# A change to a kernel

A Trainium2 kernel in raw Bass for eight cores. Each change is traced through the code before it is run; then its result is given, and at the end why.

## The inputs

From the reference program:

~~~python
D_MODEL = 1024
BATCH = 4
SEQ = 4096
DEPTH = 2
CHUNK = 64
CONV_WIDTH = 3
D_CONV = 1024
D_GMLP = 1024
GMLP_BLOCK = 128
N_GROUPS_GMLP = 8
D_POOL = 1024
POOL_WINDOWS = (2, 4, 8, 16)
POOL_GROUP = D_POOL // len(POOL_WINDOWS)
N_BRANCHES = 3
D_FF = 2816
D_IN = 3 * D_CONV + 2 * D_GMLP + D_POOL + N_BRANCHES * D_MODEL
ALPHA = (2 * DEPTH) ** 0.25
BETA = (8 * DEPTH) ** -0.25
LN_EPS = 1e-5
kernel_name = "hybrid_conv_gmlp_pool_deepnorm_adaln"
def setup_inputs(seed: int = 0) -> dict:
    key = jax.random.key(seed)
    ks = jax.random.split(key, 26)
    f32 = jnp.float32
    def nrm(k, shape, s):
        return jax.random.normal(k, shape, f32) * s
    L = DEPTH
    w_in_scale = D_MODEL ** -0.5
    return {
        "x": nrm(ks[0], (BATCH, SEQ, D_MODEL), 1.0),
        "c": nrm(ks[1], (BATCH, D_MODEL), 1.0),
        "w_ada": nrm(ks[2], (L, D_MODEL, 6 * D_MODEL), 0.5 * D_MODEL ** -0.5),
        "b_ada": nrm(ks[3], (L, 6 * D_MODEL), 0.02),
        "w_in": nrm(ks[4], (L, D_MODEL, D_IN), w_in_scale),
        "b_in": nrm(ks[5], (L, D_IN), 0.01),
        "conv_a": nrm(ks[6], (L, CONV_WIDTH, D_CONV), 0.5),
        "w_a_out": nrm(ks[7], (L, D_CONV, D_MODEL), D_CONV ** -0.5),
        "ln_v_g": 1.0 + nrm(ks[8], (L, D_GMLP), 0.02),
        "ln_v_b": nrm(ks[9], (L, D_GMLP), 0.02),
        "w_spatial": nrm(ks[10], (L, N_GROUPS_GMLP, GMLP_BLOCK, GMLP_BLOCK), 0.5 * GMLP_BLOCK ** -0.5),
        "b_spatial": 1.0 + nrm(ks[11], (L, N_GROUPS_GMLP, GMLP_BLOCK), 0.02),
        "w_b_out": nrm(ks[12], (L, D_GMLP, D_MODEL), D_GMLP ** -0.5),
        "w_pool": nrm(ks[13], (L, len(POOL_WINDOWS), POOL_GROUP, POOL_GROUP), POOL_GROUP ** -0.5),
        "pool_scale": 1.0 + nrm(ks[14], (L, D_POOL), 0.02),
        "w_o": nrm(ks[15], (L, D_MODEL, D_MODEL), BETA * D_MODEL ** -0.5),
        "ln1_g": 1.0 + nrm(ks[16], (L, D_MODEL), 0.02),
        "ln1_b": nrm(ks[17], (L, D_MODEL), 0.02),
        "w_up": nrm(ks[18], (L, D_MODEL, 2 * D_FF), w_in_scale),
        "b_up": nrm(ks[19], (L, 2 * D_FF), 0.01),
        "conv_ffn": nrm(ks[20], (L, CONV_WIDTH, D_FF), 0.5),
        "conv_ffn_b": nrm(ks[21], (L, D_FF), 0.01),
        "w_down": nrm(ks[22], (L, D_FF, D_MODEL), BETA * D_FF ** -0.5),
        "ln2_g": 1.0 + nrm(ks[23], (L, D_MODEL), 0.02),
        "ln2_b": nrm(ks[24], (L, D_MODEL), 0.02),
    }
~~~

## The kernel

This version passes the check below. Parts that the changes do not touch are left out, as marked.

~~~python
import numpy as np
from contextlib import ExitStack
import concourse.bass as bass
import concourse.mybir as mybir
from concourse.bass_utils import run_bass_kernel_spmd
F32 = mybir.dt.float32
BF16 = mybir.dt.bfloat16
AF = mybir.ActivationFunctionType
ALU = mybir.AluOpType
D = 1024
SEQ = 4096
NBATCH = 4
DEPTH = 2
DFF = 2816
NFC = DFF // 128
ALPHA = (2 * DEPTH) ** 0.25
EPS = 1e-5
POOL_W = (2, 4, 8, 16)
PAIRS = (3, 2, 1, 0)
TT = 1152
TOK_IN = 2 * TT
W0 = 1088
W1 = 1041
TOK0 = 128
HEAD = 1920
TOK_OUT = TT - TOK0 + W1
LEAD = 16
ROWE = 1168
SEGE = 400
NW = 9
NROW = 5
NSEG = 10
NLN = 4
SLOT = 2048
HIST = 108
PE_START = 42.0
SQ_ON_VECTOR = tuple(range(24))
ONES_MIX = 5
ONES_FFN = 1
ONES_END = 3
V_BIN = 0
V_BADA = 72
V_CONVA = 120
# ... lines 44 to 47 left out
V_BUP = 176
V_CONVF = 220
V_CONVFB = 286
V_LNVG = 308
V_LNVB = 316
NV = 324
# ... lines 54 to 56 left out
    def chunk(mat, cc, nk=8):
        for k in range(nk):
            blocks.append((mat, k, cc))
    def close():
        assert len(blocks) % 16 == 0
        for i in range(0, len(blocks), 16):
            plan.append(("B", blocks[i:i + 16]))
        del blocks[:]
# ... lines 65 to 94 left out
PLAN = slot_plan()
NPLAN = len(PLAN)
WIDE_AT = next(i for i, _s in enumerate(PLAN) if _s[0] == "B" and _s[1][0][0] == "w_o")
WHERE = {}
# ... lines 99 to 104 left out
CUTS = {(0, 0): [(TOK0 - 2, 508), (508, 854), (854, TT)], (1, 0): [(TOK0, 508), (508, 854), (854, TT)],
        (0, 1): [(0, 364), (364, 726), (726, W0)], (1, 1): [(0, 364), (364, 726), (726, W1)]}
ORDER = [(0, 0), (1, 0), (0, 1), (1, 1)]
XB = [(HIST, 508), (508, 854), (854, TT), (0, HIST)]
XC = CUTS[0, 1]
SPARE = NW + NROW
H0_SPLIT = 6
def is_own(l, run):
    return l == 0 and run == 0
def ffn_cuts(l, run):
    cuts = list(CUTS[l, run])
    if is_own(l, run):
        cuts[0] = (TOK0, cuts[0][1])
    return cuts
def stretches_of(l, run):
    c0 = CUTS[l, run][0][0]
    if c0 >= 128:
        return [(c0, 512), (512, 896), (896, TT)]
    return [(c0, 384), (384, 768), (768, CUTS[l, run][2][1])]
def v_blocks(l, run):
    return list(range(CUTS[l, run][0][0] // 128, 9))
def mix_steps(l, run):
    steps = [("A", c, s) for c, s in ((0, 0), (1, 0), (0, 1), (1, 1), (2, 0), (2, 1), (3, 0), (3, 1), (0, 2), (1, 2), (2, 2), (3, 2))]
    vb = v_blocks(l, run)
    for n, (c, s) in enumerate([(c, s) for c in range(4, 8) for s in range(3)]):
        if n < len(vb):
            steps.append(("V", vb[n], 0))
        steps.append(("A", c, s))
    return steps
NB = 7
SKEW = 2
UP_ORDER = [(c, s) for s in range(3) for c in range(NB)] + [(c, s) for c in range(NB, NFC) for s in range(3)]
WO_GROUPS = ((0, 1, 2, 3), (4, 5), (6, 7))
WO_LATE = (0, 1)
WO_EARLY = (2, 3, 4, 5, 6, 7)
def norm_number(kind, l, run, s):
    return ORDER.index((l, run)) * 6 + (3 if kind == "f" else 0) + s
def slot_places():
# ... lines 143 to 146 left out
    place, nth, before = {}, {}, {}
    count = 0
    for l, run in ORDER:
# ... lines 150 to 161 left out
PLACE, NTH, BEFORE = slot_places()
def last_in_row(r, l, run):
    at = ORDER.index((l, run))
    mine = [k for k in PLACE if PLACE[k] == NW + r and ORDER.index(k[:2]) < at]
    return max(mine, key=lambda k: (ORDER.index(k[:2]), k[2])) if mine else None
def slot_done(l, run, i):
    kind = PLAN[i]
# ... lines 169 to 188 left out
class Log:
    def __init__(self, nc, es):
        self.nc = nc
        self.es = es
        self.sem = {}
        self.n = {}
        self.at = {}
        self.clock = {}
        self.bank = {}
        self.dry = True
    def tick(self, name, key, step):
        if name not in self.sem:
            self.sem[name] = self.es.enter_context(self.nc.semaphore("s_" + name))
        self.n[name] = self.n.get(name, 0) + step
        self.at[(name,) + key] = self.n[name]
        return self.sem[name], step
    def sig(self, name, *key):
        return self.tick(name, key, 1)
    def land(self, name, *key):
        return self.tick(name, key, 16)
    def value(self, name, key):
        if self.dry:
            return self.at.get((name,) + key, 0)
        return self.at[(name,) + key]
    def again(self):
        self.n = {}
        self.dry = False
class Side:
    def __init__(self, e, log):
        self.e = e
        self.log = log
        self.past = {}
    def wait_ge(self, name, *key):
        v = self.log.value(name, key)
        if v > self.past.get(name, 0):
            self.past[name] = v
            self.e.wait_ge(self.log.sem[name], v)
class Quiet:
    def then_inc(self, sem, step):
        return self
    def wait_ge(self, sem, value):
        return self
    def matmul(self, *a, **k):
        return self
    def activation(self, *a, **k):
        return self
    def tensor_tensor(self, *a, **k):
        return self
    def tensor_scalar(self, *a, **k):
        return self
    def scalar_tensor_tensor(self, *a, **k):
        return self
    def tensor_copy(self, *a, **k):
        return self
    def memset(self, *a, **k):
        return self
    def bn_stats(self, *a, **k):
        return self
    def bn_aggr(self, *a, **k):
        return self
    def dma_start(self, *a, **k):
        return self
class Ring:
    def __init__(self, places):
        self.places = places
        self.n = 0
        self.by = []
        self.of = {}
    def take(self, key, freed_by):
        i = self.n
        self.n += 1
        self.by.append(freed_by)
        self.of[key] = self.places[i % len(self.places)]
        was = self.by[i - len(self.places)] if i >= len(self.places) else None
        return self.of[key], was
# ... lines 264 to 276 left out
def build_program():
    nc = bass.Bass("TRN2", target_bir_lowering=False)
    es = ExitStack()
    with es:
        def din(name, shape):
            return nc.dram_tensor(name, list(shape), F32, kind="ExternalInput").ap()
# ... lines 283 to 294 left out
        y = nc.dram_tensor("y", [128, 8, TOK_OUT], F32, kind="ExternalOutput").ap()
        def sb(name, shape, dt):
            return es.enter_context(nc.sbuf_tensor(name, list(shape), dt))
        xT = sb("xT", [128, 8, TT], F32)
# ... lines 299 to 302 left out
        segs = sb("segs", [128, NSEG, SEGE], F32)
# ... lines 304 to 312 left out
        ones = sb("ones_s", [128, 128], BF16)
# ... lines 314 to 321 left out
        PS = es.enter_context(nc.psum_tensor("PS", [128, 8, 512], F32))
# ... lines 323 to 330 left out
        log = Log(nc, es)
        def T(*key):
            return log.clock[key]
        def V(l, col, n=1):
            return vecs[:, l, col:col + n]
        def slot(l, run, i):
            p = PLACE[l, run, i]
            if p == SPARE:
                return spare
            ap = wsl[:, p, :] if p < NW else rows[:, p - NW, 0:SLOT // 2]
            return ap.bitcast(BF16)
        def bank(*key):
            return PS[:, log.bank.get(key, 0), :]
        def prod_row(c):
            return rows[:, 0, :] if c == 3 else lent[c % 4 % 3]
        def h_ready(e, kind, l, run, s, k):
            if kind == "m" and is_own(l, run):
                if s == 1:
                    e.wait_ge("hv", k)
                elif s == 0 and k >= H0_SPLIT:
                    e.wait_ge("h0v", s, k)
                else:
                    e.wait_ge("h0", s, k)
            elif kind == "m" and l == 0:
                e.wait_ge("hn", k)
            elif kind == "m":
                e.wait_ge("h", norm_number("f", l - 1, run, s), k)
            else:
                e.wait_ge("h", norm_number("m", l, run, s), k)
        def norm_span(num):
            l, run = ORDER[num // 6]
            kind, s = ("f", num % 3) if num % 6 >= 3 else ("m", num % 3)
            lo, hi = (ffn_cuts(l, run) if kind == "f" else CUTS[l, run])[s]
            return kind, l, run, s, lo, hi
        def norm_sums(num):
            kind, _l, _run, _s, lo, hi = norm_span(num)
            plane = fS if kind == "f" else hT
            return plane[:, 0, lo:hi], plane[:, 1, lo:hi]
        def norm_bufs(num):
            return lns[:, 2 * (num % 2), :], lns[:, 2 * (num % 2) + 1, :]
        LASTNORM = 23
        def squares_on(num):
            return "rqv" if num in SQ_ON_VECTOR else "rq"
        def norm_time(num):
            kind, l, run, s = norm_span(num)[:4]
            return max(T("on", num, 1), T("po" if kind == "m" else "dn", l, run, 7, s) + 2.3)
        def units_of(l, run):
            return [(c, s) for c, s in UP_ORDER]
        def tensor_program(e):
            p = Side(e, log)
            now = [PE_START]
            banks = Ring(list(range(8)))
            ones_next = []
            def take(key, freed_by):
                b, was = banks.take(key, freed_by)
                log.bank[key] = b
                return b, was
            def mm(out, lhsT, rhs, start, stop, n):
                now[0] += n / 2400.0 + 0.0025
                return p.e.matmul(out, lhsT, rhs, start=start, stop=stop)
            def end(ins, name, *key):
                ins.then_inc(*log.sig(name, *key))
                log.clock[(name,) + key] = now[0]
            def norm_ones(num):
                lo, hi = norm_span(num)[4:]
                ss, sq = norm_sums(num)
                for q, src in enumerate((ss, sq)):
                    b, was = take(("on", num, q), ("msq", num) if q == 0 else ("var", num))
                    p.wait_ge(*was)
                    p.wait_ge("rs" if q == 0 else squares_on(num), num, 7)
                    end(mm(PS[:, b, 0:hi - lo], ones[:], src, True, True, hi - lo), "on", num, q)
            def group_done():
                for it in list(ones_next):
                    it[1] -= 1
                    if it[1] <= 0:
                        ones_next.remove(it)
                        norm_ones(it[0])
            def proj(l, run, name, key, freed_by, mat, cc, src, lo, hi, ready, nk=8):
                b, was = take((name,) + key, freed_by)
                if was is not None:
                    p.wait_ge(*was)
                for k in range(nk):
                    i, q = WHERE[mat, k, cc]
                    p.wait_ge("w%d" % PLACE[l, run, i], l, run, i)
                    ready(k)
                    ins = mm(PS[:, b, 0:hi - lo], slot(l, run, i)[:, q * 128:(q + 1) * 128], src[:, k, lo:hi], k == 0, k == nk - 1, hi - lo)
                end(ins, name, *key)
                group_done()
            def mixing(l, run):
                g = (l, run)
                parts = CUTS[g]
                own = is_own(l, run)
                def ready(s):
                    return lambda k: h_ready(p, "m", l, run, s, k)
                def ready_all(k):
                    for s in range(3):
                        h_ready(p, "m", l, run, s, k)
                def spatial_rows():
                    for hh in range(2):
                        b, was = take(("bs",) + g + (hh,), ("bsb",) + g + (hh,))
                        p.wait_ge(*was)
                        p.wait_ge("wz", l)
                        p.wait_ge("ones")
                        end(mm(PS[:, b, 0:512], ones[:], wsT[:, l, 4 * hh:4 * hh + 4, :].rearrange("p a b -> p (a b)"), True, True, 512), "bs", l, run, hh)
                for kind, a, s in mix_steps(l, run):
# ... lines 436 to 465 left out
                def branch(jp, jj, br, s):
# ... lines 467 to 470 left out
                    if br == 0:
                        proj(l, run, "py", key, ("gy",) + key, "w_a_out", j, preA, lo, hi, lambda k: p.wait_ge("preA", l, run, k, s))
                    elif br == 1:
                        proj(l, run, "py", key, ("gy",) + key, "w_b_out", j, preB, lo, hi, lambda k: p.wait_ge("preB", l, run, 7, 2))
                    else:
                        b, was = take(("py",) + key, ("gy",) + key)
                        p.wait_ge(*was)
                        p.wait_ge("wpl", l, run, 7)
                        p.wait_ge("dt", l, run, jp, s, 0)
                        p.wait_ge("dt", l, run, jp, s, 1)
                        d = segs[:, 5 + s, :].bitcast(BF16)
                        for kc in range(2):
# ... lines 483 to 523 left out
                def up_gate(c, s):
                    lo, hi = parts[s]
                    proj(l, run, "ug", g + (c, s), ("f",) + g + (c, s), "w_up", NFC + c, hT, lo, hi, lambda k: h_ready(p, "f", l, run, s, k))
# ... lines 527 to 529 left out
                    def ready(k, s=s):
                        if s > 0:
                            h_ready(p, "f", l, run, s - 1, k)
                        h_ready(p, "f", l, run, s, k)
# ... lines 534 to 549 left out
        def ada_times(l, kind):
            if kind == "m":
                ks = list(range(16, 40))
                t0, t1 = T("py", l, 0, 2 * PAIRS[0], 2, 0), T("py", l, 0, 2 * PAIRS[-2] + 1, 2, 2) - 4.0
                return [((l, k), t0 + (n + 0.5) * (t1 - t0) / len(ks)) for n, k in enumerate(ks)]
            ks = [(l, k) for k in range(40, 48)] + ([(1, k) for k in range(16)] if l == 0 else [])
            t0, t1 = T("ua", l, 0, 2, 0) + 6.0, T("ug", l, 0, 17, 2)
            return [(k, t0 + (n + 0.5) * (t1 - t0) / len(ks)) for n, k in enumerate(ks)]
        def ada_rows():
            out = []
            for l in range(DEPTH):
                for kind in ("m", "f"):
                    for n, (key, t) in enumerate(ada_times(l, kind)):
                        r = (2, 3, 4)[n % 3] if kind == "m" else (0, 1, 2)[n % 3]
                        if n >= 3:
                            was = ("asum",) + ada_times(l, kind)[n - 3][0]
                        elif kind == "m":
                            was = ("bsfree", l, 0) if r == 2 else ("wpl", l, 0, 3 if r == 3 else 7)
                        else:
                            was = ("dt", l, 0, 0, 2, 1) if r < 2 else ("asum",) + ada_times(l, "m")[-1 - (23 - 0) % 3][0]
                        out.append((key, t, r, was))
            return out
        FIRST_ADA = [i // 2 + (8 if i % 2 == 0 else 0) for i in range(16)]
        def first_row(i):
            if i < 13:
                return big[:, i * 2 * D:(i + 1) * 2 * D].bitcast(F32)
            return rows[:, i - 13, 0:D]
        def scalar_program(e):
            a = Side(e, log)
            zx_ring, cv_ring = Ring([0, 1]), Ring([2, 3, 4])
            u_ring = Ring([8, 9])
            acc_ring, th_ring = Ring([0, 1, 2]), Ring([3, 4])
            sq_ring = Ring([8, 9])
            a_ring, fcv_ring = Ring([0, 1, 2]), Ring([3, 4, 5, 6, 7])
            def take(ring, name, key, freed_by):
                i, was = ring.take((name,) + key, freed_by)
                log.bank[("seg", name) + key] = i
                if was is not None:
                    a.wait_ge(*was)
                return segs[:, i, :]
            def act(out, in_, func, bias=0.0, scale=1.0):
                return a.e.activation(out=out, in_=in_, func=func, bias=bias, scale=scale)
            def start():
                yield 0.0
                a.wait_ge("crow")
                act(crow[:], crow[:], AF.Silu).then_inc(*log.sig("csilu"))
                for i, k in enumerate(FIRST_ADA):
                    w = first_row(i)
                    a.wait_ge("dot", 0, k)
                    a.e.activation(out=w, in_=w, func=AF.Identity, bias=0.0, scale=1.0, accum_out=ada[:, 0, k:k + 1]).then_inc(*log.sig("asum", 0, k))
                    if i >= 11:
                        h0(0, i - 11)
                for c in range(5, H0_SPLIT):
                    h0(0, c)
            def h0(s, c):
                lo, hi = XB[s]
                a.wait_ge("x0_%d" % s)
                a.wait_ge("der0", c)
                act(hT[:, c, lo:hi], xT[:, c, lo:hi], AF.Identity, bias=der[:, 0, 1, c:c + 1], scale=der[:, 0, 0, c:c + 1]).then_inc(*log.sig("h0", s, c))
            def h0_later(s):
                for c in range(8):
                    yield T("zb", 0, 0, 1, 0) + (4.0 if s == 2 else 20.0) + 0.5 * c
                    h0(s, c)
            def step_a(l, run, c, s):
# ... lines 614 to 620 left out
                a.wait_ge("zx", *key)
                act(zx[:, 0:hi - e0], bank("zx", *key)[:, 0:hi - e0], AF.Identity, bias=V(l, V_BIN + 16 + c)).then_inc(*log.sig("zxs", *key))
                yield T("zc", *key) + 0.8
                cv = take(cv_ring, "cv", key, ("preA",) + key)
                a.wait_ge("prod", *key)
                act(cv[:, 0:hi - lo], prod_row(c)[:, at + lo:at + hi], AF.Identity, scale=V(l, V_CONVA + 16 + c)).then_inc(*log.sig("cv", *key))
            def step_v(l, run, b):
                r = rows[:, 3 + b % 2, :]
                for hf in range(2):
                    yield T("v", l, run, b, hf) + 0.9
                    a.wait_ge("vb", l, run, b, hf)
                    g = r[:, hf * 512:(hf + 1) * 512]
                    act(g, g, AF.Gelu_apprx_tanh).then_inc(*log.sig("gl", l, run, b, hf))
            def step_u(l, run, gg, t):
                lo, hi = stretches_of(l, run)[t]
                key = (l, run, gg, t)
                yield T("pu", *key) + 0.1
                u = take(u_ring, "u", key, ("preB",) + key)
                a.wait_ge("pu", *key)
                act(u[:, 0:hi - lo], bank("pu", *key)[:, 0:hi - lo], AF.Gelu_apprx_tanh, bias=V(l, V_BIN + 24 + gg)).then_inc(*log.sig("u", *key))
            def step_q(l, run, c, s):
                g = (l, run)
# ... lines 643 to 646 left out
                if s == 0:
                    if c // 2 == PAIRS[0]:
                        a.wait_ge("wpl", l, run, 7)
                    else:
                        a.wait_ge("dt", l, run, c // 2 + 1, 2, 1)
                a.wait_ge("pz", l, run, c, s)
                act(rows[:, c % 2, at + e0:at + hi], bank("pz", l, run, c, s)[:, 0:hi - e0], AF.Identity, bias=V(l, V_BIN + 40 + c)).then_inc(*log.sig("q", l, run, c, s))
            def step_th(l, run, j, br, s):
                lo, hi = CUTS[l, run][s]
# ... lines 656 to 664 left out
                a.wait_ge("gate", *key)
                act(th[:, 0:n], bank("gate", *key)[:, 0:n], AF.Tanh, bias=hb[:, l, br * 8 + j:br * 8 + j + 1], scale=0.5).then_inc(*log.sig("th", *key))
            def pair_residuals(l, run, jp):
                t = T("py", l, run, 2 * jp + 1, 2, 2)
                cs = [2 * jp, 2 * jp + 1] + ([2 * PAIRS[-1], 2 * PAIRS[-1] + 1] if jp == PAIRS[-2] else [])
                for n, (c, s) in enumerate([(c, s) for c in cs for s in range(3)]):
                    yield t - 14.0 + 0.9 * n
                    lo, hi = CUTS[l, run][s]
                    x = xT[:, c, lo:hi]
                    if l == 0 and run == 0:
                        h_ready(a, "m", l, run, s, c)
                        if s == 0:
                            a.wait_ge("h0", 3, c)
                        act(x, x, AF.Identity, bias=0.0, scale=ALPHA).then_inc(*log.sig("res1", l, run, c, s))
                    elif l == 0:
                        a.wait_ge("x1_%d" % s)
                        act(x, x, AF.Identity, bias=0.0, scale=ALPHA).then_inc(*log.sig("res1", l, run, c, s))
                    else:
                        a.wait_ge("h", norm_number("f", l - 1, run, s), c)
                        act(x, x, AF.Identity, bias=der[:, l - 1, 7, c:c + 1], scale=der[:, l - 1, 6, c:c + 1]).then_inc(*log.sig("res1", l, run, c, s))
            def squares(num):
                kind, l, run, s, lo, hi = norm_span(num)
                n = hi - lo
                name, of = ("po", "resm") if kind == "m" else ("dn", "resf")
                rq = norm_bufs(num)[1]
                for j in range(8):
                    yield T(name, l, run, j, s) + 0.8
                    if j == 0:
                        if num >= 2:
                            a.wait_ge("xn", num - 2, 7)
                        a.wait_ge(of, l, run, 0, s)
                        act(rq[:, 0:n], xT[:, 0, lo:hi], AF.Square).then_inc(*log.sig("sq", num, 0))
                        continue
                    sq = take(sq_ring, "sq", (num, j), (squares_on(num), num, j))
                    a.wait_ge(of, l, run, j, s)
                    act(sq[:, 0:n], xT[:, j, lo:hi], AF.Square).then_inc(*log.sig("sq", num, j))
                    if num == LASTNORM and j == 5:
                        act(warm[:, 0:1], epsc[:, 0:1], AF.Ln)
            def norm(num):
                kind, l, run, s, lo, hi = norm_span(num)
                n = hi - lo
                rq = norm_bufs(num)[1][:, 0:n]
                rs = norm_bufs(num)[0][:, 0:n]
                t = norm_time(num)
                yield t + 0.1
                a.wait_ge("on", num, 0)
                act(rs, bank("on", num, 0)[:, 0:n], AF.Identity, scale=1.0 / D).then_inc(*log.sig("mean", num))
                a.wait_ge(squares_on(num), num, 7)
                act(rq, bank("on", num, 0)[:, 0:n], AF.Square, scale=1.0 / D).then_inc(*log.sig("msq", num))
                yield t + 2.0
                a.wait_ge("var", num)
                act(rq, rq, AF.Ln, bias=epsc[:, 0:1], scale=1.0).then_inc(*log.sig("ln", num))
                a.wait_ge("ln", num)
                act(rq, rq, AF.Exp, bias=0.0, scale=-0.5).then_inc(*log.sig("rstd", num))
                for c in range(8):
                    yield t + 7.0 + 0.6 * c
                    x = xT[:, c, lo:hi]
                    if kind == "f" and l == DEPTH - 1:
                        a.wait_ge("xn", num, c | 1)
                        act(x, x, AF.Identity, bias=V(l, V_LN2B + c), scale=V(l, V_LN2G + c)).then_inc(*log.sig("fin", run, s, c))
                        continue
                    dl, dc = (l, 2) if kind == "m" else (l + 1, 0)
                    if c == 0:
                        a.wait_ge("der2" if kind == "m" else "der1", dl)
                    a.wait_ge("xn", num, c | 1)
                    act(hT[:, c, lo:hi], x, AF.Identity, bias=der[:, dl, dc + 1, c:c + 1], scale=der[:, dl, dc, c:c + 1]).then_inc(*log.sig("h", num, c))
            def up_a(l, run, c, s):
                g = (l, run)
                lo, hi = ffn_cuts(l, run)[s]
                n = hi - lo
                own = is_own(l, run)
                e0 = lo if s == 0 and not own else lo - 2
                key = g + (c, s)
                yield T("ua", *key) + 0.1
                if c == 0 and s == 0:
                    a.wait_ge("mbf", l, run, 1, 2)
                av = take(a_ring, "af", key, ("fc2",) + key)
                a.wait_ge("ua", *key)
                act(av[:, 2 - (lo - e0):2 + n], bank("ua", *key)[:, 0:hi - e0], AF.Identity, bias=V(l, V_BUP + c)).then_inc(*log.sig("af", *key))
                yield T("ua", *key) + 0.9
                cv = take(fcv_ring, "fcv", key, ("f",) + key)
                a.wait_ge("af", *key)
                act(cv[:, 0:n], av[:, 2:2 + n], AF.Identity, bias=0.0, scale=V(l, V_CONVF + 2 * NFC + c)).then_inc(*log.sig("fcv", *key))
                yield T("ua", *key) + 4.4
                a.wait_ge("fc2", *key)
                act(cv[:, 0:n], cv[:, 0:n], AF.Gelu_apprx_tanh, bias=V(l, V_CONVFB + c)).then_inc(*log.sig("fg", *key))
            def ffn_residuals(l, run):
                for cc in range(8):
                    c, s = UP_ORDER[24 + 4 * cc]
                    t = T("ua", l, run, c, s)
                    for n, (lo, hi) in enumerate(ffn_cuts(l, run)):
                        yield t + 1.5 + 2.4 * n
                        a.wait_ge("h", norm_number("m", l, run, n), cc)
                        x = xT[:, cc, lo:hi]
                        act(x, x, AF.Identity, bias=der[:, l, 5, cc:cc + 1], scale=der[:, l, 4, cc:cc + 1]).then_inc(*log.sig("res2", l, run, cc, n))
            def ada_sum(key, t, r):
                l, k = key
                yield t + 3.4
                w = rows[:, r, 0:D]
                a.wait_ge("dot", l, k)
                a.e.activation(out=w, in_=w, func=AF.Identity, bias=0.0, scale=1.0, accum_out=ada[:, l, k:k + 1]).then_inc(*log.sig("asum", l, k))
            def next_h0():
                t = T("ug", 1, 0, 21, 2)
                for c in range(8):
                    yield t + 3.0 + 6.0 * c
                    a.wait_ge("ug", 1, 0, 21, 2)
                    a.wait_ge("row%d" % (c % 3), "x", c)
                    act(hT[:, c, :], rows[:, c % 3, 0:TT], AF.Identity, bias=der[:, 0, 1, c:c + 1], scale=der[:, 0, 0, c:c + 1]).then_inc(*log.sig("hn", c))
            chains = [start(), h0_later(2), h0_later(3), next_h0()]
            for key, t, r, _was in ada_rows():
# ... lines 775 to 788 left out
        def vector_program(e):
            v = Side(e, log)
            mx_ring = Ring([5, 6, 7])
            def seg(*key):
                return segs[:, log.bank.get(("seg",) + key, 0), :]
            def tt(out, in0, in1, op):
                return v.e.tensor_tensor(out=out, in0=in0, in1=in1, op=op)
            def stt(out, in0, s, in1, op0, op1):
                return v.e.scalar_tensor_tensor(out=out, in0=in0, scalar=s, in1=in1, op0=op0, op1=op1)
            def ts(out, in0, s1, op0, s2=None, op1=None):
                if op1 is None:
                    return v.e.tensor_scalar(out=out, in0=in0, scalar1=s1, scalar2=None, op0=op0)
                return v.e.tensor_scalar(out=out, in0=in0, scalar1=s1, scalar2=s2, op0=op0, op1=op1)
            def cp(out, in_):
                return v.e.tensor_copy(out=out, in_=in_)
            def first_scale(c):
                v.wait_ge("vecs")
                v.wait_ge("asum", 0, c)
                stt(der[:, 0, 0, c:c + 1], ada[:, 0, 8 + c:9 + c], 1.0, V(0, V_BADA + 8 + c), ALU.add, ALU.add)
                tt(der[:, 0, 1, c:c + 1], ada[:, 0, c:c + 1], V(0, V_BADA + c), ALU.add).then_inc(*log.sig("der0", c))
            def start():
                yield 0.0
                v.e.memset(mhalf[:], -0.5).then_inc(*log.sig("mhalf"))
                v.e.memset(ones[:], 1.0).then_inc(*log.sig("ones"))
                v.e.memset(epsc[:], EPS).then_inc(*log.sig("epsc"))
                for i, k in enumerate(FIRST_ADA):
# ... lines 815 to 821 left out
                for c in range(H0_SPLIT, 8):
                    lo, hi = XB[0]
                    v.wait_ge("x0_0")
                    v.wait_ge("der0", c)
                    ts(hT[:, c, lo:hi], xT[:, c, lo:hi], der[:, 0, 0, c:c + 1], ALU.mult, der[:, 0, 1, c:c + 1], ALU.add).then_inc(*log.sig("h0v", 0, c))
                for l in range(DEPTH):
                    ts(der[:, l, 4, :], V(l, V_LN1G, 8), ALPHA, ALU.mult)
# ... lines 829 to 832 left out
            def h0_second():
                for c in range(8):
                    yield PE_START + 2.0 + 0.4 * c
                    lo, hi = XB[1]
                    v.wait_ge("x0_1")
                    v.wait_ge("der0", c)
                    ts(hT[:, c, lo:hi], xT[:, c, lo:hi], der[:, 0, 0, c:c + 1], ALU.mult, der[:, 0, 1, c:c + 1], ALU.add).then_inc(*log.sig("hv", c))
            def spatial_zero(l):
                yield T("bs", 0, 0, 0) + (20.0 if l else -3.0)
                v.wait_ge("wsT%d" % l)
                v.e.memset(wsT[64:128, l, :, 0:64], 0.0).then_inc(*log.sig("wz", l))
            def step_a(l, run, c, s):
# ... lines 845 to 873 left out
                cv = seg("cv", *key)
                v.wait_ge("cv", *key)
                if s == 0 and not own:
                    v.wait_ge("pc", *key)
                v.wait_ge("prod", *key)
                stt(cv[:, 0:m], row[:, at + lo - 1:at + hi - 1], V(l, V_CONVA + 8 + c), cv[:, 0:m], ALU.mult, ALU.add).then_inc(*log.sig("cv1", *key))
                yield T("zc", *key) + 2.8
                v.wait_ge("cv1", *key)
                stt(cv[:, 0:m], row[:, at + lo - 2:at + hi - 2], V(l, V_CONVA + c), cv[:, 0:m], ALU.mult, ALU.add).then_inc(*log.sig("cv2", *key))
                if s == 2 and first:
                    cp(prodcar[:, l, c, :], row[:, at + TT - 2:at + TT]).then_inc(*log.sig("pcar", l, c))
                yield max(T("zc", *key) + 3.6, T("zb", *key) + 0.1)
                v.wait_ge("cv2", *key)
                v.wait_ge("zb", *key)
                stt(preA[:, c, lo:hi], bank("zb", *key)[:, 0:m], V(l, V_BIN + c), cv[:, 0:m], ALU.add, ALU.mult).then_inc(*log.sig("preA", *key))
            def step_v(l, run, b):
                gv = rows[:, 3 + b % 2, :]
# ... lines 891 to 912 left out
            def bias_rows(l, run):
                for hh in range(2):
                    yield T("bs", l, run, hh) + 0.2
                    v.wait_ge("row2", "bsb", l, run)
                    v.wait_ge("bs", l, run, hh)
                    for q in range(4):
                        gg = 4 * hh + q
                        w = rows[:, 2, gg * 128:(gg + 1) * 128]
                        ins = stt(w, bank("bs", l, run, hh)[:, q * 128:(q + 1) * 128], V(l, V_LNVB + gg), w, ALU.mult, ALU.add)
                    ins.then_inc(*log.sig("bsb", l, run, hh))
            def step_u(l, run, gg, t):
                key = (l, run, gg, t)
# ... lines 925 to 945 left out
                else:
                    ins = stt(mx[:, 0:nb * 128].rearrange("p (b i) -> p b i", b=nb), bk[:, 0:nb * 128].rearrange("p (b i) -> p b i", b=nb),
                              V(l, V_LNVG + gg), bs.rearrange("p (b i) -> p b i", b=1).broadcast_to([128, nb, 128]), ALU.mult, ALU.add)
                ins.then_inc(*log.sig("mx", *key))
                yield max(T("mix", *key) + 1.6, T("zb", l, run, 7, 2) + 2.0)
                if gg == 0:
# ... lines 952 to 955 left out
            def pool_weights(l, run):
                for h in range(2):
                    for q in range(4):
                        yield T("pu", l, run, 4 + 2 * h, 0) + 0.9 * q
                        kw = 2 * h + q // 2
                        v.wait_ge("row1", "psc", l, run)
                        v.wait_ge("row%d" % (3 + h), "wpool", l, run)
                        v.wait_ge("pu", l, run, 0, 0)
                        tt(wpl[:, 4 * h + q, :], rows[:, 3 + h, q * 256:(q + 1) * 256], rows[:, 1, kw * 256:(kw + 1) * 256], ALU.mult).then_inc(*log.sig("wpl", l, run, 4 * h + q))
            def bias_free(l):
                yield T("mix", l, 0, 7, 2) + 2.0
                v.e.memset(warm[:, 0:1], 0.0).then_inc(*log.sig("bsfree", l, 0))
            def ladder(l, run, jp):
# ... lines 969 to 977 left out
                for ci in range(2):
# ... lines 979 to 981 left out
                    if jp != PAIRS[0]:
                        v.wait_ge("dt", l, run, jp + 1, 2, 1)
                    else:
                        v.wait_ge("wpl", l, run, 7)
# ... lines 986 to 990 left out
                for two in (turns[0:2], turns[2:4], turns[4:6]):
                    ready = max(T("pz", l, run, 2 * jp + ci, s) for ci, s in two) + 0.7
                    for lev in range(jp + 1):
                        sh = 1 << lev
                        need = win - 2 * sh
                        for k, (ci, s) in enumerate(two):
# ... lines 997 to 1004 left out
                            if lev == 0:
# ... lines 1006 to 1011 left out
                                if two != turns[0:2]:
                                    past = turns[turns.index((ci, s)) - 2]
                                    v.wait_ge("dt", l, run, jp, past[1], past[0])
                                tt(o[:, 0:n + need], q[:, x0 - need:x0 + n], q[:, x0 - need - 1:x0 + n - 1], ALU.add).then_inc(*log.sig("lad", l, run, c, s, lev))
                            else:
                                v.wait_ge("lad", l, run, c, s, lev - 1)
                                tt(o[:, 0:n + need], p[:, sh:sh + n + need], p[:, 0:n + need], ALU.add).then_inc(*log.sig("lad", l, run, c, s, lev))
                    for k, (ci, s) in enumerate(two):
# ... lines 1020 to 1032 left out
                        if jp != PAIRS[0]:
                            v.wait_ge("py", l, run, 2 * jp + 3, 2, s)
                        stt(d[:, ci * 400:ci * 400 + n], o[:, 0:n], 1.0 / win, rows[:, ci, x0:x0 + n], ALU.mult, ALU.subtract).then_inc(*log.sig("dt", l, run, jp, s, ci))
                if first:
                    for ci in range(2):
                        c = 2 * jp + ci
                        cp(qcar[:, l, c, 1:LEAD], rows[:, ci, at + TT - 15:at + TT]).then_inc(*log.sig("qcar", l, c))
            def branch(l, run, j, s):
                lo, hi = CUTS[l, run][s]
                n = hi - lo
                for br in range(3):
# ... lines 1044 to 1047 left out
                    v.wait_ge("th", *key)
                    v.wait_ge("py", *key)
                    stt(th[:, 0:n], th[:, 0:n], 1.0, bank("py", *key)[:, 0:n], ALU.add, ALU.mult).then_inc(*log.sig("gy", *key))
                    if br == 0:
                        continue
# ... lines 1053 to 1059 left out
            def residual_in(num):
                kind, l, run, s, lo, hi = norm_span(num)
                name, out, res = ("po", "resm", "res1") if kind == "m" else ("dn", "resf", "res2")
                for j in range(8):
                    yield T(name, l, run, j, s) + 0.1
                    x = xT[:, j, lo:hi]
                    gate = der[:, l, 8, j:j + 1] if kind == "m" else ada[:, l, 40 + j:41 + j]
                    v.wait_ge(name, l, run, j, s)
                    v.wait_ge(res, l, run, j, s)
                    v.wait_ge("gate1" if kind == "m" else "gate2", l)
                    stt(x, bank(name, l, run, j, s)[:, 0:hi - lo], gate, x, ALU.mult, ALU.add).then_inc(*log.sig(out, l, run, j, s))
            def channel_sums(num):
# ... lines 1072 to 1076 left out
                for j in range(1, 8):
# ... lines 1078 to 1080 left out
                    if j > 1:
                        v.wait_ge("rs", num, j - 1)
                    tt(ss if j == 7 else rs[:, 0:n], xT[:, 0, lo:hi] if j == 1 else rs[:, 0:n], xT[:, j, lo:hi], ALU.add).then_inc(*log.sig("rs", num, j))
                    if squares_on(num) == "rqv":
                        yield t + 1.8
                        v.wait_ge("sq", num, j)
                        if j > 1:
                            v.wait_ge("rqv", num, j - 1)
                        tt(sq if j == 7 else rq[:, 0:n], rq[:, 0:n], seg("sq", num, j)[:, 0:n], ALU.add).then_inc(*log.sig("rqv", num, j))
            def norm(num):
                kind, _l, _run, _s, lo, hi = norm_span(num)
# ... lines 1092 to 1098 left out
                v.wait_ge("msq", num)
                v.wait_ge("on", num, 1)
                stt(rstd, bank("on", num, 1)[:, 0:n], 1.0 / D, rstd, ALU.mult, ALU.subtract).then_inc(*log.sig("var", num))
                for c in range(0, 8, 2):
                    yield t + 1.8 + 0.5 * c
# ... lines 1104 to 1106 left out
                for c in range(0, 8, 2):
# ... lines 1108 to 1110 left out
                    v.wait_ge("rstd", num)
                    tt(x, x, rstd2, ALU.mult).then_inc(*log.sig("xn", num, c + 1))
            def up_a(l, run, c, s):
                key = (l, run, c, s)
# ... lines 1115 to 1119 left out
                yield t + 1.9
                v.wait_ge("fcv", *key)
                if s == 0 and not own:
                    if first:
# ... lines 1124 to 1132 left out
                if s == 2 and first:
                    cp(afcar[:, l, c, :], av[:, n:n + 2]).then_inc(*log.sig("fcar", l, c))
                stt(cv[:, 0:n], av[:, 1:1 + n], V(l, V_CONVF + NFC + c), cv[:, 0:n], ALU.mult, ALU.add).then_inc(*log.sig("fc1", *key))
                yield t + 3.0
                v.wait_ge("fc1", *key)
                stt(cv[:, 0:n], av[:, 0:n], V(l, V_CONVF + c), cv[:, 0:n], ALU.mult, ALU.add).then_inc(*log.sig("fc2", *key))
            def up_g(l, run, c, s):
                key = (l, run, c, s)
                lo, hi = ffn_cuts(l, run)[s]
                yield T("ug", *key) + 0.1
                v.wait_ge("ug", *key)
                v.wait_ge("fg", *key)
                stt(fT[:, c, lo:hi], bank("ug", *key)[:, 0:hi - lo], V(l, V_BUP + NFC + c), seg("fcv", *key)[:, 0:hi - lo], ALU.add, ALU.mult).then_inc(*log.sig("f", *key))
            def ada_dot(key, t, r):
                l, k = key
                yield t
                w = rows[:, r, 0:D]
                v.wait_ge("row%d" % r, "ada", l, k)
                tt(w, w, crow[:], ALU.mult).then_inc(*log.sig("dot", l, k))
            def ada_bias(l, k0, n):
                v.wait_ge("asum", l, k0 + n - 1)
                return tt(ada[:, l, k0:k0 + n], ada[:, l, k0:k0 + n], V(l, V_BADA + k0, n), ALU.add)
            def derive_mix(l):
                times = ada_times(l, "m")
                yield times[7][1] + 3.5
                ada_bias(l, 16, 8).then_inc(*log.sig("ab", l, 16))
                v.wait_ge("ab", l, 16)
                ts(der[:, l, 8, :], ada[:, l, 16:24], 0.5, ALU.mult).then_inc(*log.sig("gate1", l))
                yield times[23][1] + 3.5
                ada_bias(l, 24, 16).then_inc(*log.sig("ab", l, 24))
                v.wait_ge("ab", l, 24)
                scale(l, 2, ada[:, l, 32:40], V(l, V_LN1G, 8), V(l, V_LN1B, 8), ada[:, l, 24:32], "der2")
            def scale(l, at, sc, gain, base, shift, name):
                stt(der[:, l, at, :], sc, 1.0, gain, ALU.add, ALU.mult).then_inc(*log.sig("dr", l, at, 0))
                stt(der[:, l, at + 1, :], sc, 1.0, base, ALU.add, ALU.mult).then_inc(*log.sig("dr", l, at, 1))
                v.wait_ge("dr", l, at, 1)
                tt(der[:, l, at + 1, :], der[:, l, at + 1, :], shift, ALU.add).then_inc(*log.sig(name, l))
            def derive_ffn(l):
                times = ada_times(l, "f")
                yield times[7][1] + 3.5
                ada_bias(l, 40, 8).then_inc(*log.sig("gate2", l))
                if l == 0:
                    yield times[23][1] + 3.5
                    ada_bias(1, 0, 16).then_inc(*log.sig("ab", 1, 0))
                    v.wait_ge("ab", 1, 0)
                    scale(1, 0, ada[:, 1, 8:16], V(0, V_LN2G, 8), V(0, V_LN2B, 8), ada[:, 1, 0:8], "der1")
# ... lines 1179 to 1195 left out
        def gpsimd_program(e):
            g = Side(e, log)
            def load(l, run, i):
# ... lines 1199 to 1202 left out
                if p == SPARE:
# ... lines 1204 to 1206 left out
                    else:
                        g.wait_ge("dn", *ORDER[ORDER.index((l, run)) - 1], 7, 2)
                elif p >= NW:
                    r = p - NW
                    if r < 2:
                        g.wait_ge("dt", l, run, 0, 2, r)
                    elif r == 2:
                        g.wait_ge("mx", l, run, 7, 2)
# ... lines 1215 to 1244 left out
            def power(l, run, b):
                yield T("v", l, run, b, 1) + 2.9
                st = stat[:, b % 4, :]
                g.wait_ge("mhalf")
                g.wait_ge("veps", l, run, b)
                g.e.tensor_tensor(out=st[:, 15:16], in0=st[:, 14:15], in1=mhalf[:, 0:1], op=ALU.pow).then_inc(*log.sig("pow", l, run, b))
            def square_sums(num):
# ... lines 1252 to 1256 left out
                for j in range(1, 8):
                    yield T(name, l, run, j, s) + 1.5
                    g.wait_ge("sq", num, j)
                    if j > 1:
                        g.wait_ge("rq", num, j - 1)
                    q = segs[:, log.bank.get(("seg", "sq", num, j), 0), :]
                    g.e.tensor_tensor(out=sq if j == 7 else rq[:, 0:n], in0=rq[:, 0:n], in1=q[:, 0:n], op=ALU.add).then_inc(*log.sig("rq", num, j))
# ... lines 1264 to 1270 left out
            def first_x(s):
                lo, hi = XB[s]
                d.e.dma_start(out=xT[:, :, lo:hi], in_=xs[:, :, lo:hi]).then_inc(*log.land("x0_%d" % s))
# ... lines 1274 to 1288 left out
            def row_free(r, l, run):
                was = last_in_row(r, l, run)
                if was is not None:
                    d.wait_ge(*slot_done(*was))
# ... lines 1293 to 1319 left out
            def ada_load(key, t, r, was):
                l, k = key
                yield t - 9.0
                d.wait_ge(*was)
                d.e.dma_start(out=rows[:, r, 0:D], in_=wada_d[l, k]).then_inc(*log.land("row%d" % r, "ada", l, k))
            def next_x():
                t = T("ug", 1, 0, 21, 2)
                for c in range(8):
                    yield t - 6.0 + 6.0 * c
                    if c >= 3:
                        d.wait_ge("hn", c - 3)
                    else:
                        d.wait_ge("asum", *ada_times(1, "f")[(-2, -1, -3)[c]][0])
                    d.e.dma_start(out=rows[:, c % 3, 0:TT], in_=xs[:, c, TT:2 * TT]).then_inc(*log.land("row%d" % (c % 3), "x", c))
# ... lines 1334 to 1366 left out
            def _(e):
                tensor_program(e)
            @block.scalar
            def _(e):
                scalar_program(e)
            @block.vector
            def _(e):
                vector_program(e)
            @block.gpsimd
            def _(e):
                gpsimd_program(e)
            @block.sync
            def _(e):
                sync_program(e)
    return nc
def _fm(v, nch):
    return np.ascontiguousarray(np.asarray(v, np.float32).reshape(nch, 128).T)
_CACHE = {}
# ... lines 1385 to 1430 left out
    for core in range(8):
# ... lines 1432 to 1452 left out
    for core in range(8):
# ... lines 1454 to 1461 left out
~~~

## The check

Each version is built for the chip and then run in the instruction-level simulator with its race detector on. The run must end, and the outputs must be finite and agree with the reference within bounds. A version can fail by a data race, a semaphore race, a deadlock, NaN or inf, wrong values, a read of memory that it has not written, or a refusal by the build. The simulator fills memory that was never written with NaN and refuses most reads of bytes that still belong to an earlier tile.

## Change 1, to the kernel above

~~~diff
--- before.py
+++ after.py
@@ -369,8 +369,12 @@
         def norm_bufs(num):
             return lns[:, 2 * (num % 2), :], lns[:, 2 * (num % 2) + 1, :]
         LASTNORM = 23
+        def plane(num, j):
+            s = num % 3
+            buf = (segs[:, 8, :], segs[:, 9, :], norm_bufs(num)[1], segs[:, 5 + s, :])[j // 2]
+            return buf.bitcast(BF16)[:, (j % 2) * 400:(j % 2 + 1) * 400]
         def squares_on(num):
-            return "rqv" if num in SQ_ON_VECTOR else "rq"
+            return "sq" if num % 6 < 3 else "rqv" if num in SQ_ON_VECTOR else "rq"
         def norm_time(num):
             kind, l, run, s = norm_span(num)[:4]
             return max(T("on", num, 1), T("po" if kind == "m" else "dn", l, run, 7, s) + 2.3)
@@ -398,6 +402,11 @@
                     b, was = take(("on", num, q), ("msq", num) if q == 0 else ("var", num))
                     p.wait_ge(*was)
                     p.wait_ge("rs" if q == 0 else squares_on(num), num, 7)
+                    if q == 1 and num % 6 < 3:
+                        for j in range(8):
+                            ins = mm(PS[:, b, 0:hi - lo], ones[:], plane(num, j)[:, 0:hi - lo], j == 0, j == 7, hi - lo)
+                        end(ins, "on", num, 1)
+                        continue
                     end(mm(PS[:, b, 0:hi - lo], ones[:], src, True, True, hi - lo), "on", num, q)
             def group_done():
                 for it in list(ones_next):
@@ -580,7 +589,7 @@
             u_ring = Ring([8, 9])
             acc_ring, th_ring = Ring([0, 1, 2]), Ring([3, 4])
             sq_ring = Ring([8, 9])
-            a_ring, fcv_ring = Ring([0, 1, 2]), Ring([3, 4, 5, 6, 7])
+            a_ring, fcv_rings = Ring([0, 1, 2]), {g: Ring([3, 4, 5, 6, 7]) for g in ORDER}
             def take(ring, name, key, freed_by):
                 i, was = ring.take((name,) + key, freed_by)
                 log.bank[("seg", name) + key] = i
@@ -689,6 +698,18 @@
                 rq = norm_bufs(num)[1]
                 for j in range(8):
                     yield T(name, l, run, j, s) + 0.8
+                    if kind == "m":
+                        if j == 0 and s > 0:
+                            a.wait_ge("on", num - 1, 1)
+                        if j == 4:
+                            a.wait_ge("dt", l, run, 0, 2, 1)
+                            if num >= 2:
+                                a.wait_ge("xn", num - 2, 7)
+                        if j == 6:
+                            a.wait_ge("py", l, run, 1, 2, s)
+                        a.wait_ge(of, l, run, j, s)
+                        act(plane(num, j)[:, 0:n], xT[:, j, lo:hi], AF.Square).then_inc(*log.sig("sq", num, j))
+                        continue
                     if j == 0:
                         if num >= 2:
                             a.wait_ge("xn", num - 2, 7)
@@ -709,7 +730,10 @@
                 yield t + 0.1
                 a.wait_ge("on", num, 0)
                 act(rs, bank("on", num, 0)[:, 0:n], AF.Identity, scale=1.0 / D).then_inc(*log.sig("mean", num))
-                a.wait_ge(squares_on(num), num, 7)
+                if kind == "m":
+                    a.wait_ge("on", num, 1)
+                else:
+                    a.wait_ge(squares_on(num), num, 7)
                 act(rq, bank("on", num, 0)[:, 0:n], AF.Square, scale=1.0 / D).then_inc(*log.sig("msq", num))
                 yield t + 2.0
                 a.wait_ge("var", num)
@@ -742,7 +766,9 @@
                 a.wait_ge("ua", *key)
                 act(av[:, 2 - (lo - e0):2 + n], bank("ua", *key)[:, 0:hi - e0], AF.Identity, bias=V(l, V_BUP + c)).then_inc(*log.sig("af", *key))
                 yield T("ua", *key) + 0.9
-                cv = take(fcv_ring, "fcv", key, ("f",) + key)
+                if (c, s) == (4, 0):
+                    a.wait_ge("on", norm_number("m", l, run, 2), 1)
+                cv = take(fcv_rings[g], "fcv", key, ("f",) + key)
                 a.wait_ge("af", *key)
                 act(cv[:, 0:n], av[:, 2:2 + n], AF.Identity, bias=0.0, scale=V(l, V_CONVF + 2 * NFC + c)).then_inc(*log.sig("fcv", *key))
                 yield T("ua", *key) + 4.4
~~~

### Trace

1. The hunks in order.
 - `plane(num, j)`: eight bf16 planes per mixing norm. j 0,1 lie in segs 8; 2,3 in segs 9; 4,5 in `norm_bufs(num)[1]`; 6,7 in segs 5+s. Each is a 400-element half.
 - `squares_on`: gives "sq" when `num % 6 < 3`.
 - `norm_ones`: for q == 1 of a mixing norm, eight accumulating matmuls over the planes, one increment of "on".
 - `fcv_ring` becomes one ring [3..7] per (l, run).
 - `squares`: the "m" branch with waits on "on", "dt", "xn", "py".
 - scalar `norm`: "m" waits for `on(num,1)` before the square of the mean.
 - `up_a`: at (4, 0), a wait on `on` of the third mixing norm.

2. Shapes. The widest mixing cut is 126..508 = 382; the others are 354 at most in the upper half of the range (346, 298) and 364, 362, 362 in the second run. A 400-float segment is 800 bf16, so halves 0:400 and 400:800 hold them. `lns` is declared in a left-out line; its width is unseen. Its printed use by the norms reaches 382 floats, and SEGE is 400. If it is SEGE wide, the upper half fits. The cuts just listed correct "354": the first run's other cuts are 508-128 = 380, 346 and 298, all under 400.

3. Arithmetic. Before, x² was summed over chunks into one plane and one ones-matmul summed the partitions. Now `start` is j == 0 and `stop` is j == 7 over eight planes in one bank with no other matmul between them, so the bank ends with the sum of 1024 squares. The Trainium skill's PSUM page states that only the first matmul of a group clears the written bits and the rest accumulate, which is what these flags ask. Operands are both bf16 in SBUF; ScalarE writes bf16 into SBUF, not PSUM. Rounding each square to bf16 averages out over 1024 terms. Then `stt(... 1.0 / D, rstd, ALU.mult, ALU.subtract)` is still E[x²] minus mean².

4. Semaphore for the planes. The tensor side waits `("sq", num, 7)`. ScalarE increments "sq" once per j in both kinds, and its queue is strict FIFO, so j = 7's value implies j 0..6 of that norm if the squares of one norm come before those of the next. A single in-order engine increments it, so there is no mixed-source count. "on" still gets two increments per norm.

5. Is the rq buffer overwritten while TensorE reads planes 4 and 5? Scalar `norm` writes `rq` with Square only after `a.wait_ge("on", num, 1)`; the eighth matmul carries that increment and matmuls complete in order. The mean goes to `norm_bufs(num)[0]`, after `on(num,0)`, which followed `rs` 7. That read is safe.

6. First writes of planes 4 and 5: previous owner of that slot is num - 2. For num = 6 that is norm 4, for num = 8 it is norm 6; `a.wait_ge("xn", num - 2, 7)` at j == 4 covers the last vector read of rstd. The `dt(l,run,0,2,1)` wait covers all ladder work besides.

7. Planes 6 and 7 in segs 5+s: `d = segs[:, 5 + s, :]` is read by the pool matmuls, last for pair jp = 0, j = 1, br = 2. The wait `("py", l, run, 1, 2, s)` at j == 6 uses the same key order as the ladder's `v.wait_ge("py", l, run, 2 * jp + 3, 2, s)`. Closed for each s.

8. Planes 0..3 in segs 8 and 9. For s = 0 the earlier tenant is u: vector read it for preB, then issued `resm`, which scalar awaits. The previous run's FFN squares there were read under "rqv", which scalar awaited in `norm` for kind "f". For s = 1 and 2, `a.wait_ge("on", num - 1, 1)` at j == 0 holds the overwrite until the prior norm's eight matmuls end.

9. Can that wait deadlock? The order of po groups over j and s is left out in `mixing`/`ffn`. If s = 1, j = 0 came on ScalarE before s = 0, j = 7, "on" of s = 0 could never arrive. The original code has `a.wait_ge("xn", num - 2, 7)` at j == 0, so s = 2 already had to follow the whole of norm s = 0, including its msq and rstd on ScalarE; that points to s as the outer order, though it does not prove the s = 0 / s = 1 order. With s outer, on(s0) needs only sq of s0 (earlier on ScalarE), rs of s0 and po banks freed by `resm`, both from vector. None needs a scalar instruction behind the wait. For s = 2, the banks of on(s0) are freed by msq and var, and msq stands earlier on ScalarE by the same old xn requirement.

10. Bank of on(num,0) is freed by msq, which now waits for on(num,1). Does on(num,1) need that bank? It takes the next of eight banks, so the two never wait on each other.

11. FFN segments. In each run: (0,0)→3, (1,0)→4, (2,0)→5, (3,0)→6, (4,0)→7, and (5,0) returns to 3 under `f(0,0)`. Seg 3 and 4 held th; the `mbf(l,run,1,2)` wait at (0,0) precedes. Seg 5 held planes of s = 0: h for s = 0 came after var, after on(s0,1). Seg 6 held planes of s = 1, with no new line at (3,0); ScalarE awaited on(s1,1) at j == 0 of the s = 2 squares, which comes earlier if po of s = 2 precedes ua(3,0), as the tensor time keys suggest. Seg 7 held planes of s = 2: the new wait at (4, 0). The reset ring drops old-run "f" waits for five takes, but the previous run's f reads stand on VectorE ahead of the mbf awaited at (0,0).

12. Can the (4, 0) wait hang? on(s2,1) needs ScalarE's s2 squares, timed before ua(4,0), and a tensor position a countdown after po(7,2). The line that sets the countdown is left out. A short one places it before or near ua(4,0), and no group up to there needs fcv(4,0).

13. Later reuse of segs 8 and 9 by `sq_ring`, now FFN only: the first take has no ring wait, but scalar has passed on(s2,1) at (4,0). Vector's xn writes of x follow var, on 1 and sq 7, so ScalarE's reads of x are done.

14. Removed users: `channel_sums` skips the rqv block because the name is now "sq", and `bank`/`seg` lookups for mixing squares go with it. hT plane 1 is no longer read or written as a sum. Whether GPSIMD's `square_sums` is started by SQ_ON_VECTOR or by the name is a left-out line.

15. Weighing: no printed line yields a race or a cycle. The riskiest access is fcv(3,0) on seg 6, closed by `a.wait_ge("on", num - 1, 1)` in the s = 2 squares; next is the wait placement of steps 9 and 12, where a hang would be the failure. The forecast is a pass.

Verdict before the run: it passes the check (chance of passing: 76 in 100).

### Result

The version passed the check. It also gave the right result on a Trainium2 chip.

## Why change 1 passed

A near version failed with a data race:

~~~text
RaceCondition: Single-core race (core 0)
WRITE(segs) without proper synchronization with prior op READ(segs) which is PE instruction #6415, but this WRITE is only synchronized with PE instructions through #6407.
Prior Instruction I-7602 :  PE Matmult out=[dt.float32@PS_set:[[4096, 128], [1, 298]]] in=[dt.bfloat16@segs_set+5600:[[8000, 128], [1, 298]], dt.bfloat16@ones_s_set:[[128, 128], [1, 128]]] start_tensor_calc=False stop_tensor_calc=False tile_size=(128, 128) tile_position=(0, 0) 
[cut]
~~~

From that version to this one:

~~~diff
--- before.py
+++ after.py
@@ -590,5 +590,5 @@
             acc_ring, th_ring = Ring([0, 1, 2]), Ring([3, 4])
             sq_ring = Ring([8, 9])
-            a_ring, fcv_ring = Ring([0, 1, 2]), Ring([3, 4, 5, 6, 7])
+            a_ring, fcv_rings = Ring([0, 1, 2]), {g: Ring([3, 4, 5, 6, 7]) for g in ORDER}
             def take(ring, name, key, freed_by):
                 i, was = ring.take((name,) + key, freed_by)
@@ -767,5 +767,7 @@
                 act(av[:, 2 - (lo - e0):2 + n], bank("ua", *key)[:, 0:hi - e0], AF.Identity, bias=V(l, V_BUP + c)).then_inc(*log.sig("af", *key))
                 yield T("ua", *key) + 0.9
-                cv = take(fcv_ring, "fcv", key, ("f",) + key)
+                if (c, s) == (4, 0):
+                    a.wait_ge("on", norm_number("m", l, run, 2), 1)
+                cv = take(fcv_rings[g], "fcv", key, ("f",) + key)
                 a.wait_ge("af", *key)
                 act(cv[:, 0:n], av[:, 2:2 + n], AF.Identity, bias=0.0, scale=V(l, V_CONVF + 2 * NFC + c)).then_inc(*log.sig("fcv", *key))
~~~

Eight PE matmuls now read bf16 planes, and each mixing norm's planes 6 and 7 lie in `segs[:, 5 + s, :]`, segments that the FFN takes for "fcv". For s = 2 that is segment 7. No later mixing norm of the run makes ScalarE await those reads, and the wait on `on` in the scalar `norm` of s = 2 itself does not always precede the FFN's take, as the near run shows. The ring rebuilt per run closes it: segment 7 is then first taken at (4, 0), behind ScalarE's wait for `ua` of (4, 0), which PE issues after those matmuls (`ONES_MIX = 5`). The other new line, `if (c, s) == (4, 0):` with `a.wait_ge("on", norm_number("m", l, run, 2), 1)`, asks for the same reads by name. The wait suits only a ring that starts at 3: a run takes 22 × 3 = 66 segments, and 66 mod 5 = 1, so a shared ring would move one place each run.

The near version lacks both. Its message shows PE reading `segs_set+5600`, with a partition step of 8000 = 10 × 800 bf16, so 5600 = 7 × 800: segment 7, first half, plane 6. The width 298 is 1152 − 854, the s = 2 cut of (0, 0) or (1, 0). The printed part of the message does not name the writer. The two versions differ only in the segments and the ordering of the fcv takes, so it writes a taken fcv segment; likely it is ScalarE's `act(cv[:, 0:n], ...)` there, ordered with PE only through #6407, short of #6415.

The rule, from the code and the message: a ring wait on "f" covers earlier fcv tenants, not PE's plane reads; those need a wait that covers them, such as one on the reader's own increment or on a later matmul's.

The trace in hindsight. The forecast was right. Step 11 bears on it: it takes segment 7 at (4, 0) from the reset ring, though it credits "the new wait at (4, 0)". Step 15's "The riskiest access is fcv(3,0) on seg 6" is a judgement about a version in which both accesses are closed; without the two new lines the race reported is on segment 7, since +5600 is 7 × 800. Step 2's "354 at most" is false, as the step itself goes on to say: (1, 0) has a cut of 380, and (0, 1) has cuts of 364 and 362. Its "364, 362, 362 in the second run" holds for (0, 1); (1, 1) ends in 315.

Steps 2, 9, 12 and 14 rested partly on left-out lines: the lns width, the order of po groups, the countdown, the start of `square_sums`. The pass settles the feared hangs of 9 and 12 for this build, and the chip's right result agrees.

To carry over. When matmuls begin to read buffers that a later phase reuses through a ring, check that the first write of each segment there is behind a wait that covers those reads, such as one on the matmul's own increment or on a later matmul's, and that the ring's starting place in every run matches the take that carries the wait.
